# A change to a kernel

A Trainium2 kernel in Tile for eight cores. Each change is traced through the code before it is run; then its result is given, and at the end why.

## The inputs

From the reference program:

~~~python
D_MODEL = 1024
BATCH = 1
SEQ = 512
DEPTH = 2
EPS = 1e-6
N_BRANCH = 3
BRANCH_W = 1024
W_A = BRANCH_W
LRU_BLOCKS = 4
LRU_BLOCK = W_A // LRU_BLOCKS
CONV_W = 4
LRU_C = 8.0
W_B = BRANCH_W
RWKV_HEAD = 64
RWKV_HEADS = W_B // RWKV_HEAD
DECAY_LORA = 64
ICLR_LORA = 64
RWKV_GN_EPS = 64e-5
W_C = BRANCH_W
RET_HEADS = 4
RET_HEAD = W_C // RET_HEADS
RET_CHUNK = 128
ROPE_BASE = 10000.0
RET_GN_EPS = 1e-5
B_COLS = 4 * W_B + DECAY_LORA + ICLR_LORA
C_COLS = 4 * W_C
OFF_GA = W_A
OFF_B = 2 * W_A
OFF_C = OFF_B + B_COLS
OFF_M = OFF_C + C_COLS
N_IN = OFF_M + N_BRANCH * D_MODEL
kernel_name = "hybrid_rglru_rwkv7_retention_gated_merge"
_drawn_inputs = setup_float32
def setup_float32(seed: int = 0) -> dict:
    key = jax.random.key(0)
    ks = jax.random.split(key, 22)
    f32 = jnp.float32
    nrm = lambda k, shp: jax.random.normal(k, shp, f32)
    a_c = jax.random.uniform(ks[8], (DEPTH, W_A), f32, 0.9, 0.999)
    a_base = a_c ** (1.0 / LRU_C)
    return {
        "x": nrm(ks[0], (BATCH, SEQ, D_MODEL)),
        "norm_w": 1.0 + 0.02 * nrm(ks[1], (DEPTH, D_MODEL)),
        "w_in": nrm(ks[2], (DEPTH, D_MODEL, N_IN)) * D_MODEL ** -0.5,
        "b_merge": 0.02 * nrm(ks[3], (DEPTH, N_BRANCH * D_MODEL)),
        "conv_w": nrm(ks[4], (DEPTH, CONV_W, W_A)) * CONV_W ** -0.5,
        "conv_b": 0.02 * nrm(ks[5], (DEPTH, W_A)),
        "lru_gate_w": nrm(ks[6], (DEPTH, 2, LRU_BLOCKS, LRU_BLOCK, LRU_BLOCK)) * LRU_BLOCK ** -0.5,
        "lru_gate_b": 0.02 * nrm(ks[7], (DEPTH, 2, W_A)),
        "lru_lambda": jnp.log(a_base) - jnp.log1p(-a_base),
        "shift_mu": jax.random.uniform(ks[9], (DEPTH, B_COLS), f32),
        "decay_w0": jax.random.uniform(ks[10], (DEPTH, W_B), f32, -6.0, -1.0),
        "decay_w2": nrm(ks[11], (DEPTH, DECAY_LORA, W_B)) * 0.5 * DECAY_LORA ** -0.5,
        "iclr_a0": 0.1 * nrm(ks[12], (DEPTH, W_B)),
        "iclr_a2": nrm(ks[13], (DEPTH, ICLR_LORA, W_B)) * ICLR_LORA ** -0.5,
        "k_k": 0.85 + 0.05 * nrm(ks[14], (DEPTH, W_B)),
        "k_a": 1.0 + 0.05 * nrm(ks[15], (DEPTH, W_B)),
        "r_k": 0.1 * nrm(ks[16], (DEPTH, RWKV_HEADS, RWKV_HEAD)),
        "lnx_w": 1.0 + 0.02 * nrm(ks[17], (DEPTH, W_B)),
        "lnx_b": 0.02 * nrm(ks[18], (DEPTH, W_B)),
        "w_branch": nrm(ks[19], (DEPTH, N_BRANCH, BRANCH_W, D_MODEL)) * BRANCH_W ** -0.5,
        "w_out": nrm(ks[20], (DEPTH, D_MODEL, D_MODEL)) * D_MODEL ** -0.5,
        "final_norm_w": 1.0 + 0.02 * nrm(ks[21], (D_MODEL,)),
    }
def setup_float32(seed=0):
    import zlib
    import numpy as np
    out = dict(_drawn_inputs(seed))
    spreads = {}
    factors = {'b_merge': 8.0,
     'lru_gate_b': 41.992,
     'decay_w2': 6.686,
     'iclr_a0': 4.282,
     'k_k': 3.674,
     'k_a': 2.769,
     'lnx_w': 8.0,
     'lnx_b': 7.979,
     'final_norm_w': 7.553}
    for name, (base, spread) in spreads.items():
        noise = np.random.default_rng([zlib.crc32(name.encode()), seed]).standard_normal(out[name].shape)
        drawn = base * np.exp(spread * noise) if base else spread * noise
        out[name] = __import__('jax').numpy.asarray(drawn.astype(out[name].dtype))
    for name, factor in factors.items():
        out[name] = (out[name] * factor).astype(out[name].dtype)
    return out
def setup_inputs():
    return {k: jnp.asarray(v).astype(jnp.bfloat16) for k, v in setup_float32(0).items()}
~~~

## The kernel

This version passes the check below. Parts that the changes do not touch are left out, as marked.

~~~python
import math
import numpy as np
import ml_dtypes
import concourse.bass as bass
from concourse import mybir
BF = mybir.dt.bfloat16
F32 = mybir.dt.float32
I32 = mybir.dt.int32
A = mybir.ActivationFunctionType
O = mybir.AluOpType
ALL = ("core_a", "core_b", "hbm")
GROUPS = [list(range(8))]
D = 1024
L = 2
DB = {"hh", "S", "U0", "U1", "T0", "T1", "KR", "kh", "bb", "p_v", "p_r", "kp2", "EL", "em2", "PC", "p_k", "An", "tg", "thm0", "thm1", "thm2", "rkp", "sc", "kkn", "Vt", "tmB", "tmH", "Rr", "W1", "W2", "G", "Nn", "QT", "yb"}
NSEG = 2
T = 512 // NSEG
RT = T // 8
NT = T // 128
NU = 2 * NT
OFF_GA = 1024
OFF_B = 2048
OFF_C = OFF_B + 4224
OFF_M = OFF_C + 4096
DECAY_C = math.exp(-0.5)
MAGIC = 0x5F3759DF
# ... lines 27 to 51 left out
    def add(name, arr):
        nonlocal off
        cols[name] = (off, arr.shape[1])
        parts.append(arr.astype(np.float32))
        off += arr.shape[1]
# ... lines 57 to 83 left out
    def __init__(self):
        self.clk = dict(v=0.0, s=0.0, g=0.0, p=0.0, d=0.0)
        self.ready = {}
        self.fin = 0.0
        self.count = 0
    @staticmethod
    def key(ap):
        return ap.tensor.name
    def at(self, *aps):
        return max([0.0] + [self.ready.get(self.key(a), 0.0) for a in aps])
    def put(self, ap, t):
        self.ready[self.key(ap)] = t
        self.fin = max(self.fin, t)
    def engine(self, e, n):
        plan = self
# ... lines 99 to 124 left out
def kernel(tc, ins, outs):
# ... lines 126 to 133 left out
    plan = _Plan()
# ... lines 135 to 138 left out
    with es:
# ... lines 140 to 144 left out
        PB = {"f": 4, "rw": 4}
        def ptile(tag, shape=None, dt=F32):
            return ps_.tile(shape or [128, 512], dt, name=tag, tag=tag, bufs=PB[tag])
        def big(shape=None, dt=F32):
            return ptile("f", shape, dt)
        def sm(shape=None, dt=F32):
            return ptile("rw", shape, dt)
        def rt(shape=None, dt=F32):
            return ptile("f", shape, dt)
        def ro(shape=None, dt=F32):
            return ptile("f", shape, dt)
        def wk(name, shape=None, dt=BF, bufs=None):
            kw = {"bufs": bufs if bufs is not None else (2 if name in DB or name[:2] in ("sa", "xa") else 1)}
            return sp.tile(shape or [128, T], dt, name=name, tag=name, **kw)
        def dma(o, i, eng=None):
            if eng is None:
                plan.clk["d"] = max(plan.clk["d"], 2.0) + 1.46 * int(np.prod(o.shape)) / 131072
                plan.ready[plan.key(o)] = plan.clk["d"] + 2
            return (eng or nc.sync).dma_start(out=o, in_=i)
        xr = kp.tile([RT * NSEG, D], BF, name="xr", tag="xr")
        for sg in range(NSEG):
            dma(xr[sg * RT:(sg + 1) * RT, :], ins["x"][0, bass.ds(pid * RT + sg * T, RT), :])
        cst = kp.tile([128, cst_np.shape[1]], BF, name="cst")
        dma(cst[:, 0:514], cst_d[:, 0:514])
        def C(name):
            o, n = ccol[name]
            return cst[:, o:o + n]
        pnw = kp.tile([24, 128], BF, name="pnw")
        dma(pnw[0:16, :], ins["norm_w"][:, :].rearrange("l (k p) -> (l k) p", p=128), nc.scalar)
        dma(pnw[16:24, :], ins["final_norm_w"][:].rearrange("(k p) -> k p", p=128), nc.scalar)
        prm = kp.tile([128, 128], BF, name="prm")
# ... lines 176 to 178 left out
        pspec = []
        def addp(name, src, n=1, lay=True):
            nonlocal row
            if lay:
                for l in range(L):
                    pcol["%s%d" % (name, l)] = row + l * n
            else:
                pcol[name] = row
            tot = n * L if lay else n
            pspec.append((row, tot, src))
            row += tot
        own = bass.ds(pid * 128, 128)
        oth = bass.ds(mate * 128, 128)
        for nm, key in (("w0", "decay_w0"), ("a0", "iclr_a0"), ("kk", "k_k"), ("ka", "k_a")):
# ... lines 193 to 211 left out
        PD = []
# ... lines 213 to 215 left out
        W = []
        rmask = kp.tile([128, 512], BF, name="rmask")
        pend = []
        def hold(o, i_):
            pend.append((o, i_))
        def flush(n=None, dep=None):
            n = len(pend) if n is None else n
            for _ in range(min(n, len(pend))):
                o, i_ = pend.pop(0)
                if dep is not None:
                    plan.clk["d"] = max(plan.clk["d"], plan.clk["p"])
                d_ = dma(o, i_)
                if dep is not None:
                    tc.add_manual_dep(d_.ins, dep.ins.name, mybir.DependencyInfo(mybir.DependencyClass.Sync, mybir.DependencyReason.DATA), reason="pace loads")
        def early(l):
            d = {}
            wv = ins["w_in"][l].rearrange("(k p) n -> p k n", p=128)
            def ld(name, width, src, l=l):
                t = wp.tile([128, 8, width], BF, name="%s%d" % (name, l))
                hold(t[:], src)
                return t
            d["wl"] = ld("wl", 128, wv[:, :, OFF_B + 4096:OFF_B + 4224])
            for jn, nm in enumerate(["r", "k", "v", "g"]):
                pass
            d["k"] = ld("wk", 128, wv[:, :, bass.ds(OFF_B + 1024 + pid * 128, 128)])
            t = wp.tile([128, 128], BF, name="w2a2%d" % l)
            hold(t[0:64, :], ins["decay_w2"][l])
            hold(t[64:128, :], ins["iclr_a2"][l])
            d["w2a2"] = t
            if l == 0:
                hold(cst[:, 514:], cst_d[:, 514:])
            d["r"] = ld("wr", 128, wv[:, :, bass.ds(OFF_B + pid * 128, 128)])
            d["v"] = ld("wv", 128, wv[:, :, bass.ds(OFF_B + 2048 + pid * 128, 128)])
            d["g"] = ld("wg", 128, wv[:, :, bass.ds(OFF_B + 3072 + pid * 128, 128)])
            if l == 0:
                hold(rmask[:], ret_d[bass.ds(half, 1), :, :].rearrange("o p n -> p (o n)"))
            t = wp.tile([128, 2, 2, 128], BF, name="gw%d" % l)
            gsrc = ins["lru_gate_w"][l, :, 0]
            hold(t[:, 0], gsrc[:, bass.ds(par * 128, 128), :].rearrange("g p c -> p g c"))
            hold(t[:, 1], gsrc[:, bass.ds(128 - par * 128, 128), :].rearrange("g p c -> p g c"))
            d["gw"] = t
            W.append(d)
        def mid(l):
            d = W[l]
            wv = ins["w_in"][l].rearrange("(k p) n -> p k n", p=128)
            def ld2(name, width, src):
                t = wp.tile([128, 8, width], BF, name=name, tag=name)
                hold(t[:], src)
                return t
            d["rq"] = ld2("rq", 256, wv[:, :, bass.ds(OFF_C + half * 256, 256)])
            d["rk"] = ld2("rk", 256, wv[:, :, bass.ds(OFF_C + 1024 + half * 256, 256)])
            t = wp.tile([128, 8, 256], BF, name="rv", tag="rv")
            hold(t[:, :, 0:128], wv[:, :, bass.ds(OFF_C + 2048 + pid * 128, 128)])
            hold(t[:, :, 128:256], wv[:, :, bass.ds(OFF_C + 2048 + mate * 128, 128)])
            d["rv"] = t
            d["ga"] = ld2("ga", 128, wv[:, :, bass.ds(OFF_GA + pid * 128, 128)])
            d["xm"] = ld2("xm", 128, wv[:, :, bass.ds(mate * 128, 128)])
            d["xo"] = ld2("xo", 128, wv[:, :, bass.ds(pid * 128, 128)])
            d["rg"] = ld2("rg", 128, wv[:, :, bass.ds(OFF_C + 3072 + pid * 128, 128)])
        def late(l):
            d = W[l]
            wv = ins["w_in"][l].rearrange("(k p) n -> p k n", p=128)
            d["pm"] = []
            for n in range(3):
                t = wp.tile([128, 8, 128], BF, name="pm%d" % n, tag="pm%d" % n)
                hold(t[:], wv[:, :, bass.ds(OFF_M + n * 1024 + pid * 128, 128)])
                d["pm"].append(t)
            t = wp.tile([128, 24, 128], BF, name="wb", tag="wb")
            hold(t[:], ins["w_branch"][l].rearrange("n (k p) c -> p (n k) c", p=128))
            d["wb"] = t
            t = wp.tile([128, 8, 1024], BF, name="wo", tag="wo")
            hold(t[:], ins["w_out"][l].rearrange("(k p) c -> p k c", p=128))
            d["wo"] = t
        early(0)
        mid(0)
        late(0)
        flush(4)
        NR = RT * NSEG
        xT = kp.tile([128, 8, NR], F32, name="xT")
        for hb in range(2):
            pt = ro([128, 4, NR], BF)
            for k in range(4):
# ... lines 298 to 301 left out
        PN = kp.tile([128, 24], F32, name="PN")
        v.tensor_copy(PN[:], pt[:])
        def bc(ap, shape):
            return ap.to_broadcast(shape)
        def rsqrt(x, n, scale, add, mx, name, out_dt=BF, rep=0):
            xx = wk(name + "x", [128, n], F32)
            if mx is not None:
                v.tensor_scalar(xx[:], x, scale, mx, O.mult, O.max)
            else:
                v.tensor_scalar(xx[:], x, scale, add, O.mult, O.add)
            y = wk(name + "y", [128, n], F32)
            t_ = wk(name + "t", [128, n], F32)
            v.tensor_scalar(t_[:].bitcast(I32), xx[:].bitcast(I32), 1, None, O.arith_shift_right)
            v.tensor_scalar(y[:].bitcast(I32), t_[:].bitcast(I32), -1.0, float(MAGIC), O.mult, O.add)
            o = wk(name + "o", [128, n] if not rep else [128, n, rep], out_dt)
            f = 1.0
            for it in range(2):
                v.tensor_tensor(t_[:], y[:], y[:], O.mult)
                v.scalar_tensor_tensor(t_[:], t_[:], f * f, xx[:], O.mult, O.mult)
                if it == 0:
                    v.scalar_tensor_tensor(y[:], t_[:], 3.0, y[:], O.subtract, O.mult)
                    f = f * -0.5
                else:
                    v.tensor_scalar(t_[:], t_[:], 3.0, f * -0.5, O.subtract, O.mult)
                    if rep:
                        v.tensor_tensor(o[:], t_[:].unsqueeze(2).to_broadcast([128, n, rep]), y[:].unsqueeze(2).to_broadcast([128, n, rep]), O.mult)
                    else:
                        v.tensor_tensor(o[:], t_[:], y[:], O.mult)
            return o
        def allgather(dst, src, pat):
            cc, recv = opened[0], opened[1].pop(0)
            inc = cc.remote_dma_broadcast_einops(dst, src, remote_sem=recv, **pat)
            cc.wait_inc(recv, inc, acquire=[dst])
            plan.put(dst, plan.at(src) + (2.0 if "rearrange" in pat else 3.4))
        opened = [None, []]
        def opencc(outs_):
            @contextmanager
            def f():
                with tc.collective(replica_groups=GROUPS, shared_outs=outs_, sems=len(outs_)) as cc:
                    opened[0], opened[1] = cc, list(cc.sems)
                    yield
            return f()
        def norm_rows(sg):
            xs = xT[:, :, sg * RT:(sg + 1) * RT]
            sq = wk("rsq", [128, 8, RT])
            v.tensor_tensor(sq[:], xs, xs, O.mult)
            yield [sq]
            pp = ro([128, RT])
            for k in range(8):
                pe.matmul(pp[:], lhsT=C("ones"), rhs=sq[:, k, :], start=(k == 0), stop=(k == 7))
            rs = rsqrt(pp[:], RT, 1.0 / D, 1e-6, None, "rn", F32)
            tmp = wk("rtmp", [128, 8, RT], F32)
            v.tensor_tensor(tmp[:], xs, bc(rs[:].unsqueeze(1), [128, 8, RT]), O.mult)
            return tmp
        last = [None]
        def new_h():
            return gp.tile([128, 8, 8, RT], BF, name="hT", tag="hT", bufs=3)
        def send_h(l, sg, hT):
            tmp = yield from norm_rows(sg)
            hm = gp.tile([128, 8, RT], BF, name="hm", tag="hm")
            c0 = 8 * l
            last[0] = v.tensor_tensor(hm[:], tmp[:], bc(PN[:, c0:c0 + 8].unsqueeze(2), [128, 8, RT]), O.mult)
            allgather(hT[:], hm[:], dict(repeat="R p k t -> S p k R t"))
            return hT
        carry = [dict() for _ in range(L)]
        flags, H, owner, YT = {}, {}, [None], {}
        def stage(l, sg):
            hT = H[l, sg]
            bx = {}
            fl = flags[l, sg] = set()
            fp = flags.get((l, sg - 1))
            seq = l * NSEG + sg - 1
            fq = flags.get((seq // NSEG, seq % NSEG))
            def turn(name):
                while fq is not None and name not in fq:
                    yield None
            def after(*names):
                while fp is not None and not set(names) <= fp:
                    yield None
            def sends():
                while owner[0] != (l, sg):
                    yield None
            w = W[l]
            if l == 0 and sg == NSEG - 1:
                early(1)
            cy = carry[l]
            first = sg == 0
            t0 = sg * T
            def proj(wt, lo=0, al=None):
                p = (al or big)([128, T])
                for k in range(8):
                    mm = pe.matmul(p[:], lhsT=wt[:, k, lo:lo + 128], rhs=hT[:, k, :, :].rearrange("p r t -> p (r t)"), start=(k == 0), stop=(k == 7))
                if l == 0 and sg == NSEG - 1:
                    flush(1, mm)
                return p
            def shift(name, p, mu, omu):
                a = wk("sa", [128, T + 1], F32, bufs=3)
                hal = kp.tile([128, 1], F32, name="hal_%s%d" % (name, l)) if first else cy["hal" + name]
                cy["hal" + name] = hal
                if first:
                    v.memset(a[:, 0:1], 0.0)
                else:
                    v.tensor_copy(a[:, 0:1], hal[:])
                s.activation(a[:, 1:T + 1], p[:], A.Copy, scale=mu)
                o = wk("p_" + name)
                v.scalar_tensor_tensor(o[:], p[:], omu, a[:, 0:T], O.mult, O.add)
                if sg < NSEG - 1:
                    v.tensor_copy(hal[:], a[:, T:T + 1])
                return o
            def psh(nm, key, j):
                return shift(nm, proj(w[key], 0, sm if nm != "g" else big), pc("mu", l, j), px("omu", l, j))
            def spread(rn_, heads, al=sm):
                pb = al([128, T])
                for tt in range(NT):
                    if heads == 2:
                        lh = rn_[:, tt * 2:tt * 2 + 2, :].rearrange("p h c -> p (h c)")
                    else:
                        lh = bc(rn_[:, tt:tt + 1], [128, 128])
                    pe.matmul(pb[:, tt * 128:(tt + 1) * 128], lhsT=lh, rhs=C("ident"), start=True, stop=True)
                return pb
            def th_r():
                yield from turn("front")
                yield [w["wl"], hT]
                wla = shift("wl", proj(w["wl"], 0, sm), pc("muL", l), px("omuL", l))
                yield [w["k"], hT]
                kx = psh("k", "k", 1)
                tw = wk("tw", [64, T])
                s.activation(tw[:], wla[0:64, :], A.Tanh)
                yield [tw]
                z = sm([128, T])
                pe.matmul(z[:], lhsT=w["w2a2"][0:64, :], rhs=tw[:], start=True, stop=True)
                za = sm([128, T])
                pe.matmul(za[:], lhsT=w["w2a2"][64:128, :], rhs=wla[64:128, :], start=True, stop=True)
                thd = wk("thd", None, F32)
                s.activation(thd[:], z[:], A.Tanh, scale=0.5, bias=px("hw0", l))
                thA = wk("thA")
                s.activation(thA[:], za[:], A.Tanh, scale=0.5, bias=px("ha0", l))
                ldc = wk("ldc", None, F32)
                v.tensor_scalar(ldc[:], thd[:], -0.5 * DECAY_C, -0.5 * DECAY_C, O.mult, O.add)
                Lc = wk("Lc", None, F32)
                v.tensor_tensor_scan(Lc[:], C("rst"), ldc[:], 0.0, O.mult, O.add)
                EL = wk("EL", [128, NT, 130], BF)
# ... lines 444 to 448 left out
                PC = wk("PC", [128, NT], F32)
                s.activation(PC[:], Lc3[:, :, 127], A.Exp)
                ksq = wk("ksq")
                s.activation(ksq[:], kx[:], A.Square, scale=pc("kk", l))
                yield [ksq]
                pss = sm([128, NU])
                for tt in range(NT):
                    pe.matmul(pss[:, tt * 2:tt * 2 + 2], lhsT=ksq[:, tt * 128:(tt + 1) * 128], rhs=C("sel"), start=True, stop=True)
                rn = rsqrt(pss[:], NU, 1.0, None, 1e-24, "kn", rep=64)
                yield [rn]
                nb = spread(rn, 2)
                kkn = wk("kkn")
                v.scalar_tensor_tensor(kkn[:], kx[:], pc("kk", l), nb[:], O.mult, O.mult)
                KR = wk("KR", [128, NT, 2, 128])
                yield [w["r"], hT]
                rx = psh("r", "r", 0)
                r3 = lambda ap: ap.rearrange("p (n t) -> p n t", n=NT)
                v.tensor_tensor(KR[:, :, 0, :], r3(kkn[:]), EL[:, :, 1:129], O.mult)
                v.tensor_tensor(KR[:, :, 1, :], r3(rx[:]), EL[:, :, 2:130], O.mult)
                kka = wk("kka")
                v.scalar_tensor_tensor(kka[:], thA[:], 1.0, kkn[:], O.add, O.mult)
                bb = wk("bb")
                v.tensor_tensor(bb[:], kka[:], em2[:], O.mult)
                kf = wk("kf")
                v.tensor_scalar(kf[:], thA[:], pc("ka", l), px("ka2", l), O.mult, O.add)
                kp2 = wk("kp2")
                v.tensor_tensor(kp2[:], kx[:], kf[:], O.mult)
                kh = wk("kh")
                v.tensor_tensor(kh[:], kp2[:], em2[:], O.mult)
                yield [w["v"], hT]
                vx = psh("v", "v", 2)
                fl.add("front")
                yield None
                sc = wk("sc", [128, NU, 4, 128])
                An = wk("An", [128, NU, 128])
                for h in range(2):
                    hs = slice(64 * h, 64 * h + 64)
                    for tt in range(NT):
                        u = h * NT + tt
                        ts_ = slice(tt * 128, tt * 128 + 128)
                        yield None
                        pq = sm([128, 4, 128])
                        pe.matmul(pq[:, 0:2, :], lhsT=bb[hs, ts_], rhs=KR[hs, tt, :, :], start=True, stop=True)
                        pe.matmul(pq[:, 2:4, :], lhsT=kh[hs, ts_], rhs=KR[hs, tt, :, :], start=True, stop=True)
                        v.tensor_tensor(sc[:, u], pq[:], C("smask").rearrange("p (a b) -> p a b", a=4), O.mult)
                    yield None
                    pa = sm([128, NT, 128])
                    for tt in range(NT):
                        ts_ = slice(tt * 128, tt * 128 + 128)
                        pe.matmul(pa[:, tt, :], lhsT=KR[hs, tt, 0, :], rhs=bb[hs, ts_], start=True, stop=True)
                    v.tensor_tensor(An[:, h * NT:(h + 1) * NT, :], pa[:], bc(C("amask").unsqueeze(1), [128, NT, 128]), O.mult)
                tmB = wk("tmB", [128, NT, 128])
                tmH = wk("tmH", [128, NT, 128])
                Rr = wk("Rr", [128, 2, NT, 128])
                yield None
                ptr = sm([128, 3, NT, 128], BF)
                for tt in range(NT):
                    ts_ = slice(tt * 128, tt * 128 + 128)
                    pe.transpose(ptr[:, 0, tt, :], bb[:, ts_], C("ident"))
                    pe.transpose(ptr[:, 1, tt, :], kh[:, ts_], C("ident"))
                    pe.transpose(ptr[:, 2, tt, :], KR[:, tt, 0, :], C("ident"))
                s.copy(tmB[:], ptr[:, 0])
                s.copy(tmH[:], ptr[:, 1])
                for h in range(2):
                    s.copy(Rr[:, h, :, 0:64], ptr[:, 2, :, 64 * h:64 * h + 64])
                yield None
                pv = sm([128, NT, 128])
                for tt in range(NT):
                    pe.matmul(pv[:, tt, :], lhsT=vx[:, tt * 128:tt * 128 + 128], rhs=C("center"), start=True, stop=True)
# ... lines 518 to 526 left out
                U = wk("U0", shp)
# ... lines 528 to 536 left out
                    def odd(ap):
                        return ap.rearrange("p (b two c) -> p b two c", two=2, c=sz)[:, :, 1, :]
                    def even(ap):
                        return ap.rearrange("p (b two c) -> p b two c", two=2, c=sz)[:, :, 0, :]
                    def cols(tile_, par_):
                        return tile_[:].rearrange("p u (b two c) -> p (u b) two c", two=2, c=sz)[:, :, par_, :]
# ... lines 543 to 584 left out
                G = wk("G", [128, NT, 128])
# ... lines 586 to 594 left out
                QT = wk("QT")
                v.tensor_tensor(QT[:], pqt[:], KR[:, :, 1, :].rearrange("p n t -> p n t"), O.add) if False else v.tensor_tensor(r3(QT[:]), r3(pqt[:]), KR[:, :, 1, :], O.add)
                yb = wk("yb")
                for tt in range(NT):
# ... lines 599 to 602 left out
                    S = cy.get("S")
# ... lines 604 to 610 left out
                    if not (sg == NSEG - 1 and tt == NT - 1):
# ... lines 612 to 614 left out
                        else:
                            pst = sm([128, 128])
                            pe.matmul(pst[:], lhsT=G[:, tt, :], rhs=S[:], start=True, stop=True)
                            v.scalar_tensor_tensor(Sn[:], pst[:], PC[:, tt:tt + 1], Nn[:, tt, :], O.mult, O.add)
                        cy["S"] = Sn
# ... lines 620 to 623 left out
                yield [ysq]
                pvs = sm([128, NU])
                for tt in range(NT):
                    pe.matmul(pvs[:, tt * 2:tt * 2 + 2], lhsT=ysq[:, tt * 128:(tt + 1) * 128], rhs=C("sel"), start=True, stop=True)
                rv = rsqrt(pvs[:], NU, 1.0 / 64, 64e-5, None, "yv", rep=64)
                yield [rv]
                yn = wk("yn")
                v.tensor_tensor(yn[:], yb[:], spread(rv, 2)[:], O.mult)
                v.tensor_scalar(yn[:], yn[:], px("hlw", l), px("hlb", l), O.mult, O.add)
                rkp = wk("rkp")
                v.tensor_tensor(rkp[:], rx[:], kp2[:], O.mult)
                yield [rkp]
                pbn = sm([128, T])
                pe.matmul(pbn[:], lhsT=RKM[l][:], rhs=rkp[:], start=True, stop=True)
                bon = wk("bon")
                v.tensor_tensor(bon[:], pbn[:], vx[:], O.mult)
                v.tensor_tensor(yn[:], yn[:], bon[:], O.add)
                while "tg" not in bx:
                    yield None
                tg = bx["tg"]
                ysb = gp.tile([128, T], BF, name="ysb", tag="ysb")
                v.tensor_tensor(ysb[:], yn[:], tg[:], O.mult)
                yield from sends()
                allgather(YT["B"][:], ysb[:], dict(repeat="R p t -> S p R t"))
                fl.add("YB")
            def th_g():
                yield from turn("g")
                yield [w["g"], hT]
                yield from after("g")
                gx = psh("g", "g", 3)
                tg = wk("tg")
                s.activation(tg[:], gx[:], A.Tanh, scale=0.5)
                v.scalar_tensor_tensor(tg[:], tg[:], 1.0, gx[:], O.add, O.mult)
                bx["tg"] = tg
                fl.add("g")
                yield None
            def th_c():
                yield from turn("C")
                def rot(key, name, dst):
                    xb = wk("xrot", [128, 2, T])
                    for e in range(2):
                        yield [w[key], hT]
                        s.copy(xb[:, e, :], proj(w[key], 128 * e)[:])
                    mc = wk("mcr", [128, 2, T])
                    ms = wk("msr", [128, 2, T])
                    cs = C("cos")[:, t0:t0 + T].unsqueeze(1).to_broadcast([128, 2, T])
                    sn = C("sin")[:, t0:t0 + T].unsqueeze(1).to_broadcast([128, 2, T])
                    v.tensor_tensor(mc[:], xb[:], cs, O.mult)
                    v.tensor_tensor(ms[:], xb[:], sn, O.mult)
                    v.tensor_tensor(dst[:, 0, :], mc[:, 0, :], ms[:, 1, :], O.subtract)
                    v.tensor_tensor(dst[:, 1, :], mc[:, 1, :], ms[:, 0, :], O.add)
                qT = wk("qT", [128, 2, T])
                yield from rot("rq", "q", qT)
                kT = wk("kTr%d" % sg, [128, 2, T])
                yield from rot("rk", "k", kT)
                rvt = wk("rvt%d" % sg, [128, NT, 256])
                for tt in range(NT):
                    yield [w["rv"], hT]
                    pv = big([128, 256])
                    for k in range(8):
                        nr = 128 // RT
                        pe.matmul(pv[:], lhsT=hT[:, k, tt * nr:(tt + 1) * nr, :].rearrange("p r t -> p (r t)"), rhs=w["rv"][:, k, :], start=(k == 0), stop=(k == 7))
                    mean = wk("rmean", [128, 1], F32)
                    vf = wk("rvf", [128, 256])
                    s.activation(vf[:], pv[:], A.Copy, accum_out=mean[:])
                    v.tensor_scalar(mean[:], mean[:], 1.0 / 256, None, O.mult)
                    v.tensor_scalar(rvt[:, tt, :], vf[:], mean[:], None, O.subtract)
                cy["kT%d" % sg], cy["rvt%d" % sg] = kT, rvt
                if l == 0 and sg == NSEG - 1:
                    mid(1)
                yield from after("kv")
                fl.add("kv")
                njt = (t0 + T) // 128
# ... lines 697 to 710 left out
                for e in range(2):
# ... lines 712 to 716 left out
                    if e == 0:
                        s.copy(ob[:], po[:])
                    s.activation(osq[:, e], po[:], A.Square)
                yield [osq]
                pvs = rt([128, NT])
                for tt in range(NT):
                    for e in range(2):
                        pe.matmul(pvs[:, tt:tt + 1], lhsT=osq[:, e, tt * 128:(tt + 1) * 128], rhs=C("ones")[:, 0:1], start=(e == 0), stop=(e == 1))
                rv = rsqrt(pvs[:], NT, 1.0 / 256, 1e-5, None, "ov")
                yield [rv]
                v.tensor_tensor(ob[:], ob[:], spread(rv, 1, rt)[:], O.mult)
                yield [w["rg"], hT]
                pg_ = proj(w["rg"])
                tg = wk("tgc")
                s.activation(tg[:], pg_[:], A.Tanh, scale=0.5)
                v.scalar_tensor_tensor(tg[:], tg[:], 1.0, pg_[:], O.add, O.mult)
                ysc = gp.tile([128, T], BF, name="ysc", tag="ysc")
                v.scalar_tensor_tensor(ysc[:], ob[:], 0.5, tg[:], O.mult, O.mult)
                fl.add("C")
                yield from sends()
                allgather(YT["C"][:], ysc[:], dict(repeat="R p t -> S p R t"))
                fl.add("YC")
            def th_a():
                yield from turn("A")
                cv = []
                for key, cw, cb in (("xo", "cwo", "cbo"), ("xm", "cwm", "cbm")):
                    yield [w[key], hT]
                    yield from after("cv" + key)
                    xa = wk("xa" + key, [128, T + 4])
                    if first:
                        v.memset(xa[:, 0:4], 0.0)
                    else:
                        s.copy(xa[:, 0:4], cy["xa" + key][:, T:T + 4])
                    s.copy(xa[:, 4:T + 4], proj(w[key])[:])
                    cy["xa" + key] = xa
                    fl.add("cv" + key)
                    acc = wk("cacc" + key, None, F32)
                    s.activation(acc[:], xa[:, 1:T + 1], A.Identity, scale=pc(cw, l, 0), bias=pc(cb, l))
                    for jx in (1, 2):
                        v.scalar_tensor_tensor(acc[:], xa[:, 1 + jx:T + 1 + jx], pc(cw, l, jx), acc[:], O.mult, O.add)
                    o = wk("conv" + key)
                    v.scalar_tensor_tensor(o[:], xa[:, 4:T + 4], pc(cw, l, 3), acc[:], O.mult, O.add)
                    cv.append(o)
                th = []
                for gi in range(2):
                    yield [w["gw"]] + cv
                    p = rt([128, T])
                    for e in range(2):
                        pe.matmul(p[:], lhsT=w["gw"][:, e, gi, :], rhs=cv[e][:], start=(e == 0), stop=(e == 1))
                    t_ = wk("th%d" % gi, None, F32)
                    s.activation(t_[:], p[:], A.Tanh, scale=0.5, bias=px("hgb", l, gi))
                    th.append(t_)
                av = wk("av", None, F32)
                s.activation(av[:], th[0][:], A.Exp, scale=px("c2", l), bias=px("c2", l))
                tu = wk("tu", None, F32)
                s.activation(tu[:], th[0][:], A.Tanh, scale=px("nc2", l), bias=px("nc2", l))
                m2 = wk("m2", None, F32)
                v.tensor_tensor(m2[:], av[:], av[:], O.mult)
                v.scalar_tensor_tensor(m2[:], m2[:], 1.0, tu[:], O.add, O.mult)
                s.activation(m2[:], m2[:], A.Sqrt)
                if first:
                    v.memset(m2[:, 0:1], 1.0)
                bi = wk("bi", None, F32)
                v.scalar_tensor_tensor(bi[:], th[1][:], 1.0, cv[0][:], O.add, O.mult)
                v.scalar_tensor_tensor(bi[:], bi[:], 0.25, m2[:], O.mult, O.mult)
                yield from after("hh")
                hh = wk("hh", None, F32)
                v.tensor_tensor_scan(hh[:], av[:], bi[:], 0.0 if first else cy["hh"][:, T - 1:T], O.mult, O.add)
                cy["hh"] = hh
                fl.add("hh")
                yield [w["ga"], hT]
                pg_ = proj(w["ga"])
                tg = wk("tga")
                s.activation(tg[:], pg_[:], A.Tanh, scale=0.5)
                v.scalar_tensor_tensor(tg[:], tg[:], 1.0, pg_[:], O.add, O.mult)
                ysa = gp.tile([128, T], BF, name="ysa", tag="ysa")
                v.tensor_tensor(ysa[:], hh[:], tg[:], O.mult)
                fl.add("A")
                yield from sends()
                allgather(YT["A"][:], ysa[:], dict(repeat="R p t -> S p R t"))
                fl.add("YA")
            def th_m():
                yield from turn("M")
                thm = bx["thm"] = []
                for n in range(3):
                    yield [w["pm"][n], hT]
                    p = proj(w["pm"][n])
                    t_ = wk("thm%d" % n)
                    s.activation(t_[:], p[:], A.Tanh, scale=0.5, bias=px("hbm", l, n))
                    thm.append(t_)
                fl.add("M")
                yield None
            def th_t():
                while owner[0] != (l, sg):
                    yield None
                mg = []
                for n in (2, 0, 1):
                    Y = YT["ABC"[n]]
                    while "Y" + "ABC"[n] not in fl or "M" not in fl:
                        yield None
                    thm = bx["thm"]
                    yield [Y, w["wb"], thm[n]]
                    p = ro([128, T])
                    for k in range(8):
                        pe.matmul(p[:], lhsT=w["wb"][:, n * 8 + k, :], rhs=Y[:, k, :], start=(k == 0), stop=(k == 7))
                    m_ = wk("mg%d" % n)
                    v.scalar_tensor_tensor(m_[:], thm[n][:], 1.0, p[:], O.add, O.mult)
                    mg.append(m_)
                v.tensor_tensor(mg[0][:], mg[0][:], mg[1][:], O.add)
                ms_ = gp.tile([128, T], BF, name="mgs", tag="mgs")
                v.tensor_tensor(ms_[:], mg[0][:], mg[2][:], O.add)
                MT = YT["MT"]
                allgather(MT[:], ms_[:], dict(rearrange="R p (S t) -> S p R t"))
                yield [MT, w["wo"]]
                pr = ro([128, 8, RT])
                for m in range(8):
                    for k in range(8):
                        pe.matmul(pr[:, m, :], lhsT=w["wo"][:, k, m * 128:(m + 1) * 128], rhs=MT[:, k, :], start=(k == 0), stop=(k == 7))
                xs = xT[:, :, sg * RT:(sg + 1) * RT]
                v.scalar_tensor_tensor(xs, pr[:], 0.5, xs, O.mult, O.add)
                if l == 0 and sg == NSEG - 1:
                    late(1)
                    flush()
                if l + 1 < L:
                    H[l + 1, sg] = YT["next"]
                    yield from send_h(l + 1, sg, YT["next"])
                else:
                    FO = YT["next"]
                    yield from finish(sg, FO)
                    dma(out[0, sg * T:(sg + 1) * T, :], FO[:].rearrange("r p f -> (r p) f"))
            return dict(t=th_t(), r=th_r(), c=th_c(), a=th_a(), g=th_g(), m=th_m())
        def finish(sg, FO):
            tmp = yield from norm_rows(sg)
            c0 = 16
            fm = wk("fm", [128, 8, RT])
            v.tensor_tensor(fm[:], tmp[:], bc(PN[:, c0:c0 + 8].unsqueeze(2), [128, 8, RT]), O.mult)
            yield [fm]
            po = ro([RT, 8, 128], BF)
            for k in range(8):
                pe.transpose(po[:, k, :], fm[:, k, :], C("ident"))
            fo = kp.tile([RT, D], BF, name="xr_fo", tag="xr")
            s.copy(fo[:], po[:].rearrange("p k c -> p (k c)"))
            allgather(FO[:], fo[:], dict(repeat="R p f -> S R p f"))
# ... lines 860 to 868 left out
        P = kp.tile([128, 128], F32, name="P")
        v.tensor_copy(P[:], pt[:])
        PX = kp.tile([128, L, 24], F32, name="PX")
        def pc(name, l, j=0):
            c = pcol["%s%d" % (name, l)] + j
            return P[:, c:c + 1]
        xcol = {"omu": 0, "omuL": 4, "hw0": 5, "ha0": 6, "ka2": 7, "hlw": 8, "hlb": 9, "c2": 10, "nc2": 11, "hgb": 12, "hbm": 14, "t0": 17, "t1": 18}
        def px(name, l, j=0, n=1):
            c = xcol[name] + j
            return PX[:, l, c:c + n]
        RKM = []
        for l in range(L):
            c0 = pcol["mu%d" % l]
            v.tensor_scalar(px("omu", l, 0, 4), P[:, c0:c0 + 4], -1.0, 1.0, O.mult, O.add)
            v.tensor_scalar(px("omuL", l), pc("muL", l), -1.0, 1.0, O.mult, O.add)
# ... lines 884 to 899 left out
            t = kp.tile([128, 128], BF, name="rkm%d" % l)
# ... lines 901 to 903 left out
        for m in range(1, 7):
            Xz[m] = kp.tile([128, NU, 128], BF, name="xz%d" % m)
            g.memset(Xz[m][:], 0.0)
        cbias = kp.tile([128, 2], F32, name="cbias")
        v.memset(cbias[:, 0:1], -math.log(2.0))
        import concourse.tile as _t
        print("FREE", _t.free_sbuf_bytes_per_partition(tc))
        order = [(l, sg) for l in range(L) for sg in range(NSEG)]
        prio = {k_: i for i, k_ in enumerate("trcagm")}
        live = {}
        started = set()
        nstage = 0
        blk = None
        with tc.manual_schedule(engines={mybir.EngineType.PE}):
            while True:
                for i, key in enumerate(order):
                    if key in started or key not in H:
                        continue
                    if i >= 2 and any(k_[0] == order[i - 2] for k_ in live):
                        continue
                    started.add(key)
                    t_in = plan.at(H[key][:])
                    for nm, gen_ in stage(*key).items():
                        live[key, nm] = [gen_, t_in]
                if owner[0] is None and nstage < len(order) and order[nstage] in started:
                    l, sg = order[nstage]
                    YT.clear()
                    for n_ in "CAB":
                        YT[n_] = gp.tile([128, 8, T], BF, name="Y" + n_, tag="Y" + n_, bufs=1)
                    YT["MT"] = gp.tile([128, 8, RT], BF, name="MT", tag="MT")
                    YT["next"] = new_h() if l + 1 < L else nc.dram_tensor("FO%d" % sg, [8, RT, D], BF)
                    blk = opencc([x_[:] for x_ in YT.values()])
                    blk.__enter__()
                    owner[0] = (l, sg)
                if not live:
                    break
                now = plan.clk["p"]
                def rank(it):
                    (key, nm), (gen_, t_) = it
                    late_ = max(0.0, t_ - now)
                    return (late_ if late_ > 0.1 else 0.0, 0 if nm == "t" else 1, order.index(key), prio[nm])
                moved = False
                for (key, nm), rec in sorted(live.items(), key=rank):
                    n0 = plan.count
                    plan.fin = 0.0
                    try:
                        need = next(rec[0])
                    except StopIteration:
                        del live[key, nm]
                        if nm == "t":
                            blk.__exit__(None, None, None)
                            owner[0] = None
                            nstage += 1
                        moved = True
                        break
                    if need is not None:
                        rec[1] = plan.at(*[x_[:] for x_ in need])
                        moved = True
                        break
                    if plan.count != n0:
                        rec[1] = max(rec[1], plan.fin)
                        moved = True
                        break
                assert moved, [k_ for k_ in live]
~~~

## The check

Each version is built for the chip and then run in the instruction-level simulator with its race detector on. The run must end, and the outputs must be finite and agree with the reference within bounds. A version can fail by a data race, a semaphore race, a deadlock, NaN or inf, wrong values, a read of memory that it has not written, or a refusal by the build. The simulator fills memory that was never written with NaN and refuses most reads of bytes that still belong to an earlier tile. Tile gives a tile its slot at its first write; tiles of one tag take their slots in the order in which the code first writes them, while other ready work may be reordered; a deadlock over slots is found when the kernel is built.

## Change 1, to the kernel above

~~~diff
--- before.py
+++ after.py
@@ -272,7 +272,7 @@
             d["xm"] = ld2("xm", 128, wv[:, :, bass.ds(mate * 128, 128)])
             d["xo"] = ld2("xo", 128, wv[:, :, bass.ds(pid * 128, 128)])
             d["rg"] = ld2("rg", 128, wv[:, :, bass.ds(OFF_C + 3072 + pid * 128, 128)])
-        def late(l):
+        def gates(l):
             d = W[l]
             wv = ins["w_in"][l].rearrange("(k p) n -> p k n", p=128)
             d["pm"] = []
@@ -280,6 +280,9 @@
                 t = wp.tile([128, 8, 128], BF, name="pm%d" % n, tag="pm%d" % n)
                 hold(t[:], wv[:, :, bass.ds(OFF_M + n * 1024 + pid * 128, 128)])
                 d["pm"].append(t)
+        def late(l):
+            d = W[l]
+            wv = ins["w_in"][l].rearrange("(k p) n -> p k n", p=128)
             t = wp.tile([128, 24, 128], BF, name="wb", tag="wb")
             hold(t[:], ins["w_branch"][l].rearrange("n (k p) c -> p (n k) c", p=128))
             d["wb"] = t
@@ -288,6 +291,7 @@
             d["wo"] = t
         early(0)
         mid(0)
+        gates(0)
         late(0)
         flush(4)
         NR = RT * NSEG
@@ -364,6 +368,7 @@
             allgather(hT[:], hm[:], dict(repeat="R p k t -> S p k R t"))
             return hT
         carry = [dict() for _ in range(L)]
+        busy = {}
         flags, H, owner, YT = {}, {}, [None], {}
         def stage(l, sg):
             hT = H[l, sg]
@@ -388,9 +393,17 @@
             first = sg == 0
             t0 = sg * T
             def proj(wt, lo=0, al=None):
+                lk = "r" if al is sm else "f"
+                yield [wt, hT]
+                while busy.get(lk):
+                    yield None
+                busy[lk] = True
                 p = (al or big)([128, T])
                 for k in range(8):
+                    if k in (3, 6):
+                        yield []
                     mm = pe.matmul(p[:], lhsT=wt[:, k, lo:lo + 128], rhs=hT[:, k, :, :].rearrange("p r t -> p (r t)"), start=(k == 0), stop=(k == 7))
+                busy[lk] = False
                 if l == 0 and sg == NSEG - 1:
                     flush(1, mm)
                 return p
@@ -409,7 +422,7 @@
                     v.tensor_copy(hal[:], a[:, T:T + 1])
                 return o
             def psh(nm, key, j):
-                return shift(nm, proj(w[key], 0, sm if nm != "g" else big), pc("mu", l, j), px("omu", l, j))
+                return shift(nm, (yield from proj(w[key], 0, sm if nm != "g" else None)), pc("mu", l, j), px("omu", l, j))
             def spread(rn_, heads, al=sm):
                 pb = al([128, T])
                 for tt in range(NT):
@@ -422,9 +435,9 @@
             def th_r():
                 yield from turn("front")
                 yield [w["wl"], hT]
-                wla = shift("wl", proj(w["wl"], 0, sm), pc("muL", l), px("omuL", l))
+                wla = shift("wl", (yield from proj(w["wl"], 0, sm)), pc("muL", l), px("omuL", l))
                 yield [w["k"], hT]
-                kx = psh("k", "k", 1)
+                kx = yield from psh("k", "k", 1)
                 tw = wk("tw", [64, T])
                 s.activation(tw[:], wla[0:64, :], A.Tanh)
                 yield [tw]
@@ -461,7 +474,7 @@
                 v.scalar_tensor_tensor(kkn[:], kx[:], pc("kk", l), nb[:], O.mult, O.mult)
                 KR = wk("KR", [128, NT, 2, 128])
                 yield [w["r"], hT]
-                rx = psh("r", "r", 0)
+                rx = yield from psh("r", "r", 0)
                 r3 = lambda ap: ap.rearrange("p (n t) -> p n t", n=NT)
                 v.tensor_tensor(KR[:, :, 0, :], r3(kkn[:]), EL[:, :, 1:129], O.mult)
                 v.tensor_tensor(KR[:, :, 1, :], r3(rx[:]), EL[:, :, 2:130], O.mult)
@@ -476,7 +489,7 @@
                 kh = wk("kh")
                 v.tensor_tensor(kh[:], kp2[:], em2[:], O.mult)
                 yield [w["v"], hT]
-                vx = psh("v", "v", 2)
+                vx = yield from psh("v", "v", 2)
                 fl.add("front")
                 yield None
                 sc = wk("sc", [128, NU, 4, 128])
@@ -650,7 +663,7 @@
                 yield from turn("g")
                 yield [w["g"], hT]
                 yield from after("g")
-                gx = psh("g", "g", 3)
+                gx = yield from psh("g", "g", 3)
                 tg = wk("tg")
                 s.activation(tg[:], gx[:], A.Tanh, scale=0.5)
                 v.scalar_tensor_tensor(tg[:], tg[:], 1.0, gx[:], O.add, O.mult)
@@ -663,7 +676,7 @@
                     xb = wk("xrot", [128, 2, T])
                     for e in range(2):
                         yield [w[key], hT]
-                        s.copy(xb[:, e, :], proj(w[key], 128 * e)[:])
+                        s.copy(xb[:, e, :], (yield from proj(w[key], 128 * e))[:])
                     mc = wk("mcr", [128, 2, T])
                     ms = wk("msr", [128, 2, T])
                     cs = C("cos")[:, t0:t0 + T].unsqueeze(1).to_broadcast([128, 2, T])
@@ -679,10 +692,16 @@
                 rvt = wk("rvt%d" % sg, [128, NT, 256])
                 for tt in range(NT):
                     yield [w["rv"], hT]
+                    while busy.get("f"):
+                        yield None
+                    busy["f"] = True
                     pv = big([128, 256])
                     for k in range(8):
+                        if k in (3, 6):
+                            yield []
                         nr = 128 // RT
                         pe.matmul(pv[:], lhsT=hT[:, k, tt * nr:(tt + 1) * nr, :].rearrange("p r t -> p (r t)"), rhs=w["rv"][:, k, :], start=(k == 0), stop=(k == 7))
+                    busy["f"] = False
                     mean = wk("rmean", [128, 1], F32)
                     vf = wk("rvf", [128, 256])
                     s.activation(vf[:], pv[:], A.Copy, accum_out=mean[:])
@@ -726,7 +745,7 @@
                 yield [rv]
                 v.tensor_tensor(ob[:], ob[:], spread(rv, 1, rt)[:], O.mult)
                 yield [w["rg"], hT]
-                pg_ = proj(w["rg"])
+                pg_ = yield from proj(w["rg"])
                 tg = wk("tgc")
                 s.activation(tg[:], pg_[:], A.Tanh, scale=0.5)
                 v.scalar_tensor_tensor(tg[:], tg[:], 1.0, pg_[:], O.add, O.mult)
@@ -738,6 +757,8 @@
                 fl.add("YC")
             def th_a():
                 yield from turn("A")
+                while "rg" not in w:
+                    yield None
                 cv = []
                 for key, cw, cb in (("xo", "cwo", "cbo"), ("xm", "cwm", "cbm")):
                     yield [w[key], hT]
@@ -747,7 +768,7 @@
                         v.memset(xa[:, 0:4], 0.0)
                     else:
                         s.copy(xa[:, 0:4], cy["xa" + key][:, T:T + 4])
-                    s.copy(xa[:, 4:T + 4], proj(w[key])[:])
+                    s.copy(xa[:, 4:T + 4], (yield from proj(w[key]))[:])
                     cy["xa" + key] = xa
                     fl.add("cv" + key)
                     acc = wk("cacc" + key, None, F32)
@@ -785,7 +806,7 @@
                 cy["hh"] = hh
                 fl.add("hh")
                 yield [w["ga"], hT]
-                pg_ = proj(w["ga"])
+                pg_ = yield from proj(w["ga"])
                 tg = wk("tga")
                 s.activation(tg[:], pg_[:], A.Tanh, scale=0.5)
                 v.scalar_tensor_tensor(tg[:], tg[:], 1.0, pg_[:], O.add, O.mult)
@@ -797,13 +818,17 @@
                 fl.add("YA")
             def th_m():
                 yield from turn("M")
+                while "pm" not in w:
+                    yield None
                 thm = bx["thm"] = []
                 for n in range(3):
                     yield [w["pm"][n], hT]
-                    p = proj(w["pm"][n])
+                    p = yield from proj(w["pm"][n])
                     t_ = wk("thm%d" % n)
                     s.activation(t_[:], p[:], A.Tanh, scale=0.5, bias=px("hbm", l, n))
                     thm.append(t_)
+                if l == 0 and sg == NSEG - 1:
+                    gates(1)
                 fl.add("M")
                 yield None
             def th_t():
@@ -941,7 +966,7 @@
                 def rank(it):
                     (key, nm), (gen_, t_) = it
                     late_ = max(0.0, t_ - now)
-                    return (late_ if late_ > 0.1 else 0.0, 0 if nm == "t" else 1, order.index(key), prio[nm])
+                    return (late_ if late_ > (0.35 if nm in "tr" else 0.1) else 0.0, 0 if nm == "t" else 1, order.index(key), prio[nm])
                 moved = False
                 for (key, nm), rec in sorted(live.items(), key=rank):
                     n0 = plan.count
~~~

### Trace

1. The diff, in order.
 - `late` is split: `gates(l)` now allocates `pm0`..`pm2` and holds their three loads. `late` keeps `wb` and `wo`.
 - The start calls `early(0)`, `mid(0)`, `gates(0)`, `late(0)`.
 - `busy` is a Python dict shared by all stages.
 - `proj` becomes a generator. It takes a lock "r" or "f", allocates one PSUM tile of tag "rw" or "f", and yields before k=3 and k=6.
 - `psh`, `th_r`, `th_g`, `rot`, `rg`, `xa`, `ga` and `th_m` use `yield from`.
 - The `pv` loop of `th_c` takes lock "f" and yields twice.
 - `th_a` waits for "rg" in `w`; `th_m` waits for "pm" in `w`.
 - `th_m` of (0,1) calls `gates(1)`.
 - `rank` gives threads t and r a tolerance of 0.35.

2. Start order of loads. Before: early, mid, pm, wb, wo. After: the same sequence of `hold` calls, so `pend` is identical for layer 0. `late` redefines `d` and `wv`, so no name is lost. This place closes on `gates(0)` standing directly before `late(0)`.

3. Is every generator driven? `proj` is used with `yield from` for wl, k, r, v, g, both halves of rq and rk, rg, xo, xm, ga and the three pm. `psh` returns `shift(nm, (yield from proj(...)), ...)`, and each of its four callers uses `yield from psh`. In `s.copy(xb[:, e, :], (yield from proj(w[key], 128 * e))[:])` the destination AP is built first, which is harmless. No printed caller is left plain.

4. Is the lock chosen to match the tag? `lk = "r" if al is sm else "f"`. The calls with `sm` allocate by `ptile("rw")`; `None` goes to `big`, tag "f". `psh` for g now passes None, and `(al or big)` still gives `big`. They match.

5. Can the lock stick? First trip: `busy.get("f")` is None, it becomes True, k=0..2 are issued, `yield []`, k=3..5, `yield []`, k=6,7, then False. `yield []` gives the driver `plan.at()` = `max([0.0])` = 0.0, with `moved = True`. The holder therefore has lateness 0 and no condition of its own, so it can always be resumed. A waiter yields None, adds no instruction, and the loop passes to the next record. `assert moved` is safe while a holder lives.

6. Does the accumulation survive the interruption? k=0 has `start`, k=7 has `stop`. Other threads may issue matmuls with `start=True` between them. The Trainium skill says that such a first matmul clears the written bits over its whole 2 KiB bank in the quadrants written. `PB` is 4 + 4 and each tile is at most [128, 512] F32 = 2048 bytes, one bank; the language pads PSUM tiles to a bank and two live tiles never share one. `p` is live until its reader, so a foreign `start` lands in another bank. The group of 256 columns stays whole.

7. Can PSUM slots deadlock, now that PE runs in the fixed order of `manual_schedule`? Suppose (0,1) `th_r` is stopped at k=3 holding one "rw" slot while (0,0) `th_r` runs. Three slots remain. Printed steps: z and za are two, `pq` is one, `pa` one, `ptr` one, `pv` one, each with a reader next to it that needs no later PE instruction. For "f": one is held, then `ro` tiles p, pr, pp, each with its reader traced before the next needs a fourth slot. The lock limits partial projections to one per tag. Parts of the solve and of `th_c` are left out, so their peak cannot be counted. Printed code needs at most about two beside the held one. No cycle follows.

8. SBUF tiles across the new yields. `xrot` has one buffer and is written at e=0 and then e=1 with yields between; only `th_c` uses it, and `turn("C")` makes the next stage wait for `fl.add("C")`. `xaxo` is allocated before `proj`, two buffers; `after` and `turn("A")` order the stages. In `shift`, `a` and `hal` are handled after the projection with no yield inside. `sa` has three buffers. The carry of `hal` for r follows the `front` turn, and for g `turn("g")`. These close.

9. Who writes the layer-1 `pm` tiles, and when is the old one last read? Tags pm0..pm2 are read in layer 0 by `th_m` of (0,0) and (0,1). `gates(1)` comes after the third projection of (0,1), and `turn("M")` puts (0,0) earlier. So all readers of the old tiles are traced before a new load is issued.

10. Is the load of pm(1) traced before its first read? `late(1)` and `flush()` at the tail of `th_t` (0,1) empty `pend`. Before that, `flush(1, mm)` runs once per projection of (0,1): 4 in r, 1 in g, 5 in c, 3 in a, 3 in m = 16. Ahead of pm stand 9 items of `early(1)` and 8 of `mid(1)`, 17 in all. So pm(1) is issued only by the final `flush()`. The new guard `while "pm" not in w` opens at `gates(1)`, before that. If `th_m` of (1,0) ran in this window it would read tiles without a write. The same question holds for xo(1), item 16.

11. Is that window reached? (1,0) starts only when no (0,0) thread lives, so after its `send_h`; its lateness starts from `plan.at(H[key])`, 3.4 after that send. The owner passes to (0,1) at the same moment, and its Y gathers also cost 3.4. From then t(0,1) ranks first, and its one long gap is the MT gather, 2.0. Order "trcagm" puts r and c first, and a projection of 8 × 256 columns is roughly 1.2, so two or three projections of r and c fill the gap: wl(1) and k(1), items 1 and 2, then perhaps rq(1), item 10. m is last. Without the change, reaching `w["pm"]` of layer 1 there would have been a missing key, and the passing code did not meet it. Tolerance 0.35 favours t and r more. The window exists but is not shown to be entered.

12. Do the new guards hang? `mid(1)` is called by `th_c` (0,1), which does not wait on layer 1, so "rg" appears. `gates(1)` precedes `fl.add("M")`, so "pm" is there when `turn("M")` opens. `W[1]` exists because `stage(0,1)` calls `early(1)` before its threads run. A call `gates(1)` cannot fail on `W[l]`.

13. Weighing. No certain fault is found. The riskiest new access is the read of pm(1) by `th_m` (1,0), whose write comes from the `flush()` in `th_t` (0,1); the rank line, with t first and m last, keeps it behind. A slot cycle through unseen lines is the second possibility. The forecast is that the version passes, with moderate confidence.

Verdict before the run: it passes the check (chance of passing: 62 in 100).

### Result

The version read memory that it had not written, or went out of bounds.

~~~text
concourse.bass_interp.WorkerFailure: Worker process crashed during simulation: 1 (exit code 1), 2 (exit code 1), 3 (exit code 1), 4 (exit code 1), 5 (exit code 1), 6 (exit code 1), 7 (exit code 1), 8 (exit code 1)
Worker 1 raised RuntimeError: Attempt to read data for sbuf tensor pm0_1454 (id: 259) accessed memory that's potentially conflicting with
- pm0_158 (line 280, id: 25)
(The other workers' errors are in this exception's `raised`, and on stderr.)
~~~

## Trying a fix

Step 10 found it. `th_m` of (1,0) reads layer 1's `pm0_1454` while its load is still in `pend`, so the bytes belong to layer 0's `pm0_158`, allocated at line 280. `while "pm" not in w` tests only the key set by `gates(1)`, never the issued load.

~~~diff
--- before.py
+++ after.py
@@ -390,4 +390,8 @@
             if l == 0 and sg == NSEG - 1:
                 early(1)
+            def loaded(wt):
+                k_ = plan.key(wt[:])
+                while l > 0 and any(plan.key(o_) == k_ for o_, _ in pend):
+                    yield None
             cy = carry[l]
             first = sg == 0
@@ -395,4 +399,5 @@
             def proj(wt, lo=0, al=None):
                 lk = "r" if al is sm else "f"
+                yield from loaded(wt)
                 yield [wt, hT]
                 while busy.get(lk):
@@ -441,4 +446,5 @@
                 tw = wk("tw", [64, T])
                 s.activation(tw[:], wla[0:64, :], A.Tanh)
+                yield from loaded(w["w2a2"])
                 yield [tw]
                 z = sm([128, T])
@@ -692,4 +698,5 @@
                 rvt = wk("rvt%d" % sg, [128, NT, 256])
                 for tt in range(NT):
+                    yield from loaded(w["rv"])
                     yield [w["rv"], hT]
                     while busy.get("f"):
~~~

Layer 1 projections, `w2a2` and `rv` now wait until no load of their tile is in `pend`, before taking a lock or a PSUM tile. `gw` stands ahead of `xo` and `xm`; `wb` and `wo` are read after the final `flush()`. Threads of (0,1) never wait on layer 1, so that `flush()` is reached. The changed order through left-out lines, and a slot cycle there, remain the risk; passing is likelier than not. Chance of passing: 80 in 100.

The patched version passed the check.

The run confirms that waiting for the issued load cures the fault; the patched version was not run on a chip. The guards on `w2a2` and `rv` were not tested alone. Layer 1 gives up projections while their loads sit in `pend`. "Threads of (0,1) never wait on layer 1" is false: `busy` is shared, so they can wait for a layer 1 holder, which takes its lock only after `loaded` and can always resume.

## Why change 1 failed

The deciding rule comes from the code and Tile's dependency tracking: the write must be traced before the read. In the passing kernel `late(1)` made the key and `flush()` issued the loads with no yield between. A chip would be harmed too: by the code's order, the matmul would take layer 0's gate weights (not run).

The trace in hindsight. Step 10 found the fault. Step 11 then set it aside with "its one long gap is the MT gather, 2.0", and step 13 let the rank line close it.

That was assumed. Step 11 also leaned on the passing code never having met the missing key, but the new yields and the 0.35 change which thread runs when, so that says nothing about this version. `th_t` also yields None until "YC", "YA" and "YB" are in `fl`; YB needs the end of `th_r` of (0,1). A thread yielding None with no new instruction is passed over and the driver goes down the ranks. Priority is not an order.

The plan hides the missing load as well: `self.ready.get(self.key(a), 0.0)` gives an unissued tile 0.0, so `yield [w["pm"][n], hT]` sees it as ready. Both lines are printed, and no printed line of the failing version makes `th_m` of (1,0) wait for `flush()`.

Step 10's 16 projections are right; its 17 items ahead of pm hold if `mid(1)` precedes `gates(1)`, which it did not state. Step 12 says that `th_c` of (0,1) "does not wait on layer 1"; through the shared `busy["f"]` it can, for a holder such as `th_g` of (1,0), though that holder can always resume, so no hang follows. The slot cycle that step 13 kept as a possibility did not appear in the patched version's run.

To carry over. Where tiles are registered before their queued loads are issued, check that each read is traced after its load is issued, by the code's own order or by a guard that tests the issue and not only the key, and do not count a scheduler's rank or a default of 0.0 in its plan as that order.
